# A change to a kernel

A Trainium2 kernel in Tile. Each change is traced through the code before it is run; then its result is given, and at the end why.

## The inputs

From the reference program:

~~~python
D_MODEL = 1024
BATCH = 1
SEQ = 256
DEPTH = 1
N_MEM = 256
D_FF = 2816
NORM_EPS = 1e-6
NEG_INF = -1e30
FORCE_SCORE = 1e4
NSA_HEADS = 8
NSA_GROUPS = 2
NSA_HPG = NSA_HEADS // NSA_GROUPS
NSA_HEAD_DIM = 64
CMP_BLOCK = 32
CMP_STRIDE = 16
CMP_HIDDEN = 256
SEL_BLOCK = 64
SEL_TOPK = 16
WINDOW = 512
WIN_QBLOCK = 128
SEL_QCHUNK = 16
REL_BUCKETS = 32
REL_MAX_DIST = 128
DN_HEADS = 4
DN_HEAD_DIM = 128
DN_CONV = 4
DN_CHUNK = 64
X_HEADS = 4
X_HEAD_DIM = 128
N_BRANCH = 3
NSA_Q = NSA_HEADS * NSA_HEAD_DIM
NSA_KV = NSA_GROUPS * NSA_HEAD_DIM
DN_W = DN_HEADS * DN_HEAD_DIM
X_W = X_HEADS * X_HEAD_DIM
IN_SPLITS = (NSA_Q, 6 * NSA_KV, 3 * NSA_HEADS, 3 * DN_W, DN_HEADS, DN_HEADS, DN_W, X_W)
IN_WIDTH = NSA_Q + 6 * NSA_KV + 3 * NSA_HEADS + 3 * DN_W + 2 * DN_HEADS + DN_W + X_W
DEPTH_2 = 2
D_CONV = D_MODEL // 2
D_POOL = D_MODEL // 2
CONV_K = 31
POOL_WINDOWS = (2, 4, 8, 16)
N_POOL_GROUPS = len(POOL_WINDOWS)
POOL_GROUP = D_POOL // N_POOL_GROUPS
N_BRANCHES = 2
def setup_inputs(seed=0):
    out = dict(first_inputs(seed))
    for name, value in second_inputs(seed + 1).items():
        if name != "x":
            out[name + "_2"] = value
    return out
def setup_inputs(seed=0):
    import zlib
    import numpy as np
    out = dict(_drawn_inputs(seed))
    spreads = {}
    factors = {'ffn1_pre_norm': 2.872,
     'ffn1_post_norm': 4.124,
     'cmp_pos_k': 8.0,
     'dn_out_norm': 3.703,
     'mem_norm': 8.0,
     'mix_post_norm': 4.019,
     'ffn2_pre_norm': 4.852,
     'ffn2_post_norm': 6.469,
     'mixer_norm_g_2': 5.493,
     'b_ada_2': 3.068,
     'conv_b_2': 8.0,
     'conv_ln_g_2': 8.0,
     'conv_ln_b_2': 8.0,
     'b_conv_out_2': 8.0,
     'pool_scale_2': 3.626,
     'ffn_norm_g_2': 3.329,
     'b_router_group_2': 8.0,
     'b_router_expert_2': 8.0}
    for name, (base, spread) in spreads.items():
        noise = np.random.default_rng([zlib.crc32(name.encode()), seed]).standard_normal(out[name].shape)
        drawn = base * np.exp(spread * noise) if base else spread * noise
        out[name] = jnp.asarray(drawn.astype(out[name].dtype))
    for name, factor in factors.items():
        out[name] = (out[name] * factor).astype(out[name].dtype)
    return out
~~~

## The kernel

This version passes the check below. Parts that the changes do not touch are left out, as marked.

~~~python
import ml_dtypes
import numpy as np
from collections import deque
from contextlib import ExitStack
import concourse.bass as bass
import concourse.bacc as bacc
import concourse.tile as tile
from concourse import mybir
from concourse.bass_utils import run_bass_kernel_spmd
F32 = mybir.dt.float32
F32R = mybir.dt.float32r
BF16 = mybir.dt.bfloat16
AF = mybir.ActivationFunctionType
ALU = mybir.AluOpType
AX = mybir.AxisListType
PSUM = bass.MemoryType.PSUM
T = 256
KD = 8
EPS = 1e-6
def fm(v):
    return np.ascontiguousarray(np.asarray(v).reshape(-1, 128).T)
def blocks(w, order):
    w = np.asarray(w)
    kc, nc_ = w.shape[0] // 128, w.shape[1] // 128
    w4 = w.reshape(kc, 128, nc_, 128).transpose(0, 2, 1, 3)
    ks = [o[0] for o in order]
    ns = [o[1] for o in order]
    b = w4[ks, ns]
    return np.ascontiguousarray(b.reshape(-1, 16, 128, 128).transpose(0, 2, 1, 3).reshape(-1, 128, 2048))
def order_nk(kc, nc_):
    return [(k, n) for n in range(nc_) for k in range(kc)]
def order_kn(kc, nc_):
    return [(k, n) for k in range(kc) for n in range(nc_)]
class Packer:
    def __init__(self):
        self.parts = []
        self.off = {}
        self.width = 0
    def add(self, name, arr):
        arr = np.asarray(arr)
        arr = arr.reshape(arr.shape[0], -1)
        if arr.shape[0] < 128:
            arr = np.concatenate([arr, np.zeros((128 - arr.shape[0], arr.shape[1]), np.float32)], 0)
        self.off[name] = (self.width, arr.shape[1])
        self.parts.append(arr)
        self.width += arr.shape[1]
    def array(self):
        return np.ascontiguousarray(np.concatenate(self.parts, 1).astype(np.float32, copy=False))
def pack_ffn(w_gate, w_up, w_down):
    wg = np.asarray(w_gate)
    both = np.concatenate([wg, np.asarray(w_up)], 1)
    nh = wg.shape[1] // 128
    order = []
    for j in range(nh):
        order += [(k, j) for k in range(KD)] + [(k, nh + j) for k in range(KD)]
    return blocks(both, order), blocks(w_down, order_kn(nh, KD))
def bucket(dist):
    exact = 16
    d = np.maximum(dist, 1).astype(np.float32)
    lb = exact + (np.log(d / np.float32(exact)) / np.float32(np.log(128 / exact)) * np.float32(16)).astype(np.int32)
    return np.where(dist < exact, dist, np.minimum(lb, 31))
# ... lines 62 to 66 left out
    same = (i[:, None] // 64) == (i[None, :] // 64)
# ... lines 68 to 91 left out
DN_SCALE = 128 ** -0.5
CAP = 32
NE = 128 // CAP
MR = 9
YL = 1
ME = 4
SH = 6
GM = 15
RC = 2
GS = 16
PL = 2
LN = ()
LP = 0
WE = 0
OFF = {'ffn1': 2, 'ffn2': 2}
WA, WB, WL, WR = 20, 14, 14, 20
SM = 2
SG = 0
W_IN_DN = 1304
def pack(inp):
    I = {n: np.asarray(v) for n, v in inp.items()}
# ... lines 113 to 120 left out
    for f in ("ffn1", "ffn2"):
        d[f + "_gu"], d[f + "_dn"] = pack_ffn(I[f + "_w_gate"][0], I[f + "_w_up"][0], I[f + "_w_down"][0])
    d["xT"] = np.ascontiguousarray(I["x"][0].T.reshape(KD, 128, T).transpose(1, 0, 2))
    d["memT"] = np.ascontiguousarray(I["mem"][0].T.reshape(KD, 128, T).transpose(1, 0, 2))
    w = I["w_in"][0]
    cols = []
    dn = W_IN_DN
    for base_c in (dn + 512, dn, dn + 1024):
        cols.append(np.arange(base_c, base_c + 512))
    kv = lambda i, gg: np.arange(512 + i * 128 + gg * 64, 512 + i * 128 + gg * 64 + 64)
    for i in (0, 1):
        for gg in (0, 1):
            cols += [kv(i, gg), kv(i, gg)]
    for i in (2, 4):
        cols.append(np.arange(512 + i * 128, 512 + i * 128 + 128))
    for c in range(4):
        cols += [np.arange(c * 64, c * 64 + 64), np.arange((4 + c) * 64, (4 + c) * 64 + 64)]
    cols.append(np.arange(3360, 3872))
    cols.append(np.arange(2848, 3360))
    cols = np.concatenate(cols)
    wp = w[:, cols]
# ... lines 142 to 144 left out
    wt = w[:, tk]
    d["wtok"] = np.ascontiguousarray(wt.reshape(2, 4, 128, 288).transpose(0, 2, 1, 3).reshape(2, 128, 1152))
    mkv = I["w_mem_kv"][0]
    d["memk"] = blocks(mkv[:, 0:512], order_nk(KD, 4))
    d["memv"] = np.ascontiguousarray(mkv[:, 512:1024].reshape(2, 4, 128, 512).transpose(0, 2, 1, 3).reshape(2, 128, 2048))
    d["wbg"] = blocks(I["w_branch_gate"][0], order_nk(KD, 24))
    for n in ("nsa", "dn", "mem"):
# ... lines 152 to 157 left out
    for n in ("k", "v"):
        w1 = I[f"cmp_{n}_w1"][0]
        d["cw1" + n] = np.ascontiguousarray(w1.reshape(2, 8, 128, 256).transpose(0, 2, 1, 3).reshape(2, 128, 2048))
        w2 = I[f"cmp_{n}_w2"][0].reshape(2, 128, 64).transpose(1, 0, 2)
        if n == "k":
            w2 = np.concatenate([w2, w2], 2)
        mix.add("cw2" + n, w2)
        pos = I["cmp_pos_" + n][0].reshape(16, 2, 64)
        mix.add("pos" + n, pos.transpose(1, 2, 0).reshape(128, 16))
    mix.add("rel", np.concatenate([I["rel_bias"], np.full((1, 8), -1e30, np.float32)], 0))
    cw = I["dn_conv_w"][0]
    cw = np.concatenate([cw[:, 512:1024], cw[:, 0:512], cw[:, 1024:1536]], 1)
    mix.add("dnw", cw.reshape(4, 12, 128).transpose(2, 1, 0))
    mix.add("alog", np.broadcast_to(I["dn_a_log"][0], (128, 4)))
    mix.add("dtb", np.broadcast_to(I["dn_dt_bias"][0], (128, 4)))
    mix.add("dn_out_norm", I["dn_out_norm"][0].reshape(128, 1))
    l2 = g["l2"]
    i = np.arange(128)
# ... lines 176 to 180 left out
    ic = np.zeros((4, 16), np.float32)
    for gi, wd in enumerate((2, 4, 8, 16)):
        ic[gi] = 1.0 / np.minimum(np.arange(1, 17), wd)
    l2.add("icount", np.broadcast_to(ic, (128, 4, 16)))
    base.add("c", fm(I["c_2"][0]))
    for l in range(2):
# ... lines 187 to 189 left out
        for n in ("conv_b", "conv_ln_g", "conv_ln_b", "b_conv_out", "pool_scale"):
            l2.add(f"{n}{l}", fm(q(n)))
        l2.add(f"conv_w{l}", q("conv_w").reshape(31, 4, 128).transpose(2, 1, 0))
        l2.add(f"wr{l}", np.concatenate([q("w_router_group"), q("w_router_expert")], 1).reshape(KD, 128, 36).transpose(1, 0, 2))
        l2.add(f"br{l}", np.broadcast_to(np.concatenate([q("b_router_group"), q("b_router_expert")]), (128, 36)))
        wa = q("w_ada").reshape(KD, 128, 3, 4, 512).transpose(2, 0, 1, 3, 4)
        d[f"ada{l}"] = np.ascontiguousarray(wa.reshape(24, 128, 2048))
        w = q("w_in")
        o = np.concatenate([np.concatenate([np.arange(512 + c * 128, 640 + c * 128), np.arange(c * 128, c * 128 + 128)]) for c in range(4)]
                           + [np.arange(1024, 3584)])
        d[f"pin{l}"] = blocks(w[:, o], order_nk(KD, 28))
        d[f"pco{l}"] = blocks(q("w_conv_out"), order_nk(4, KD))
        pw = q("pool_w").reshape(4, 128, 2, 128).transpose(1, 0, 2, 3)
        d[f"ppw{l}"] = np.ascontiguousarray(pw.reshape(128, 1024))
        d[f"pout{l}"] = blocks(q("w_out"), order_nk(KD, KD))
        gu = np.concatenate([q("w_expert_gate"), q("w_expert_up")], 2)
        d[f"egu{l}"] = np.ascontiguousarray(gu.reshape(32, 2, 4, 128, 512).transpose(0, 1, 3, 2, 4).reshape(32, 2, 128, 2048))
        d[f"edn{l}"] = np.ascontiguousarray(q("w_expert_down").reshape(32, 2, 128, 1024).transpose(0, 2, 1, 3).reshape(32, 128, 2048))
    for n, p in g.items():
        d["c_" + n] = p.array() if n not in ("mixb", "l2b") else p.array().astype(ml_dtypes.bfloat16)
    return d, {n: p.off for n, p in g.items()}
class Split:
    def __init__(self, body, raw, hw, eng):
        self.b, self.raw, self.hw, self.eng = body, raw, hw, eng
        self.parts = [None, None]
    def __getitem__(self, i):
        if self.parts[i] is None:
            b, hw = self.b, self.hw
            hi = b.hl.tile([128, 1024], F32R, name="hi", tag="hi", bufs=b.nhl)
            lo = b.hl.tile([128, 1024], F32R, name="lo", tag="lo", bufs=b.nhl)
            src = self.raw[:, i * hw:(i + 1) * hw]
            b.nc.scalar.copy(hi[:, 0:hw], src)
            b.nsplit += 1
            eng = b.nc.gpsimd if b.share and b.nsplit % b.share == 0 else self.eng
            eng.tensor_tensor(lo[:, 0:hw], src, hi[:, 0:hw].bitcast(F32), ALU.subtract)
            self.parts[i] = (hi, lo)
        return self.parts[i]
class Sums:
    def __init__(self, body, n, name, preload=None, keepwarm=0):
        self.b, self.n, self.i, self.name, self.pre = body, n, 0, name, preload
        self.ss = body.psw([128, T], name=name)
        self.keepwarm = keepwarm
    def add(self, x):
        b = self.b
        sq = b.wk.tile([128, T], F32, name="sq", tag=b.sq[0], bufs=b.sq[1])
        b.nc.scalar.activation(sq, x, AF.Square)
        self.last = b.nc.tensor.matmul(self.ss, lhsT=b.C("ones"), rhs=sq, start=self.i == 0, stop=self.i == self.n - 1)
        self.i += 1
        if self.i == self.pre:
            b.preload(AF.Sqrt, sq)
    def step(self, k, x):
        self.add(x)
        if self.i == self.n:
            if self.keepwarm:
                self.b.warm(self.keepwarm, self.last)
            self.r = self.b.rsq(self.ss, 1024, self.name + "r")
class Body:
    def __init__(self, tc, a, off, es, ring=4, hl=3):
# ... lines 248 to 250 left out
        self.cp = es.enter_context(tc.tile_pool(name="const", bufs=1))
        self.ring = es.enter_context(tc.tile_pool(name="ring", bufs=ring))
# ... lines 253 to 256 left out
        self.keep = es.enter_context(tc.tile_pool(name="keep", bufs=1))
        self.dram = es.enter_context(tc.tile_pool(name="dram", bufs=1, space=bass.MemoryType.DRAM))
        self.tiles = {}
        self.load_consts("base", self.cp)
        self.x = self.keep.tile([128, KD, T], F32, name="x")
        for k in range(0, KD, 2):
            nc.sync.dma_start(self.x[:, k:k + 2, :], a["xT"][:, k:k + 2, :])
        zf = self.keep.tile([128, 1], F32, name="zf")
        nc.vector.memset(zf, 0.0)
        self.zr = self.keep.tile([128, 1], F32R, name="zr")
        nc.vector.tensor_copy(self.zr, zf)
    def load_consts(self, grp, pool):
        w = sum(x[1] for x in self.off[grp].values())
        t = pool.tile([128, w], self.a["c_" + grp].dtype, name="c_" + grp, bufs=1)
        self.nc.scalar.dma_start(t, self.a["c_" + grp])
        for n, (o, ww) in self.off[grp].items():
            self.tiles[n] = t[:, o:o + ww]
    def phase(self, name, es, n1=6, nw=4, sq=("sq", 2)):
        self.sq = sq
        self.wk = es.enter_context(self.tc.tile_pool(name=name, bufs=2, reuse_waits="tile"))
        self.ps = es.enter_context(self.tc.tile_pool(name=name + "ps", bufs=1, space=PSUM, reuse_waits="tile"))
        self.n1 = n1
        self.nw = nw
    def C(self, name, i=None, n=1):
        t = self.tiles[name]
        return t if i is None else t[:, i:i + n]
    S = C
    def load(self, ap, w=2048, queue=None):
        pool = self.seq.popleft()
        self.seq.append(pool)
        t = pool.tile([128, 2048], F32, name="raw", tag="raw")
        (queue or self.nc.sync).dma_start(t[:, 0:w], ap)
        return t
    def split(self, raw, w=2048, eng=None):
        return Split(self, raw, w // 2, eng or self.loeng)
    def early(self, ap):
        self.first = self.wslot(ap)
        self.first[0], self.first[1]
    def wslot(self, ap, eng=None):
        return self.split(self.load(ap), eng=eng)
    def mm3(self, out, w, b, x, k, start, stop):
        nc = self.nc
        hi, lo = w[b // 8]
        b = b % 8
        xh, xl = x
        wh, wl = hi[:, b * 128:(b + 1) * 128], lo[:, b * 128:(b + 1) * 128]
        nc.tensor.matmul(out, lhsT=wh, rhs=xh[:, k, :], start=start, stop=False)
        nc.tensor.matmul(out, lhsT=wh, rhs=xl[:, k, :], start=False, stop=False)
        nc.tensor.matmul(out, lhsT=wl, rhs=xh[:, k, :], start=False, stop=stop)
    def mm3t(self, out, w, k, n, x, tt, start, stop):
        nc = self.nc
        hi, lo = w
        xh, xl = x
        tk = slice(tt * 128, tt * 128 + 128)
        c = slice(k[1] * n, k[1] * n + n)
        k = k[0]
        nc.tensor.matmul(out, lhsT=xh[:, k, tk], rhs=hi[:, c], start=start, stop=False)
        nc.tensor.matmul(out, lhsT=xh[:, k, tk], rhs=lo[:, c], start=False, stop=False)
        nc.tensor.matmul(out, lhsT=xl[:, k, tk], rhs=hi[:, c], start=False, stop=stop)
    def psw(self, shape, name="w", dt=F32):
        return self.ps.tile(shape, dt, name=name, tag="w", bufs=self.nw)
    def xsplit(self, src, hi, lo):
        nc = self.nc
        nc.scalar.copy(hi, src)
        nc.vector.tensor_tensor(lo, src, hi.bitcast(F32), ALU.subtract)
    def rsq(self, ss_ps, n, name, eps="eps", pool=None):
        nc = self.nc
        s = self.t1([128, T], name + "s")
        r = (pool or self.keep).tile([128, T], F32, name=name, tag="rr", bufs=1)
        nc.scalar.activation(s, ss_ps, AF.Sqrt, bias=self.C(eps), scale=1.0 / n)
        nc.vector.reciprocal(r, s)
        return r
    def sumsq(self, chunks, name):
        st = Sums(self, len(chunks), name)
        for c in chunks:
            st.add(c)
        return st.ss
    def normed(self, x, gain, r):
        nc = self.nc
        uh = self.b1.tile([128, KD, T], F32R, name="uh", tag="uh")
        ul = self.b1.tile([128, KD, T], F32R, name="ul", tag="ul")
        for k in range(KD):
            u = self.t1([128, T], "u")
            nc.vector.scalar_tensor_tensor(u, x[:, k, :], self.S(gain, k), r, ALU.mult, ALU.mult)
            self.xsplit(u, uh[:, k, :], ul[:, k, :])
        return uh, ul
    def scaled(self, gain):
        nc = self.nc
        uh = self.b1.tile([128, KD, T], F32R, name="uh", tag="uh")
        ul = self.b1.tile([128, KD, T], F32R, name="ul", tag="ul")
        def step(k, x):
            nc.scalar.activation(uh[:, k, :], x, AF.Copy, scale=self.S(gain, k))
            nc.vector.scalar_tensor_tensor(ul[:, k, :], x, self.S(gain, k), uh[:, k, :].bitcast(F32), ALU.mult, ALU.subtract)
        return (uh, ul), step
    def postnorm(self, x, h, ss, gain, name, steps=()):
        nc = self.nc
        r = self.rsq(ss, 1024, name + "r")
        for k in range(KD):
            t = self.t1([128, T], "t")
            nc.vector.scalar_tensor_tensor(t, h[k], self.S(gain, k), r, ALU.mult, ALU.mult)
            (nc.vector if k % 3 == 2 else nc.gpsimd).tensor_tensor(x[:, k, :], t, x[:, k, :], ALU.add)
            for f in steps:
                f(k, x[:, k, :])
    def preload(self, func, dep):
        d = self.wk.tile([128, 1], F32, name="pre", tag="pre", bufs=2)
        self.nc.scalar.activation(d, dep[:, 0:1], func, scale=0.0, bias=self.C("eps"))
    def half(self, name):
        t = self.keep.tile([128, KD], F32, name="half_" + name)
        self.nc.vector.tensor_scalar(t, self.C(name), 0.5, None, ALU.mult)
        self.tiles["half_" + name] = t
        return "half_" + name
    def accs(self):
        return [self.ps.tile([128, 2, T], F32, name=f"acc{i}", tag=f"acc{i}") for i in range(4)]
    def warm(self, n, *after):
        with ExitStack() as es:
            for i in after:
                es.enter_context(self.tc.issue_after(i.ins))
            ps = self.psw([128, 512], "warm")
            for _ in range(n):
                self.nc.tensor.matmul(ps, lhsT=self.zr.to_broadcast([128, 128]), rhs=self.zr.to_broadcast([128, 512]), start=True, stop=True)
    def zero_banks(self, acc):
        for t in acc:
            self.zero(t.rearrange("p a b -> p (a b)"))
    def ffn(self, x, name, u, r, steps, side=None, extra=9):
        with ExitStack() as es:
            self.extra_ring(es, extra)
            self.phase(name, es)
            return self.ffn_body(x, name, u, r, steps, side)
    def ffn_body(self, x, name, u, r, steps, side, mid=None, gap=None):
        nc, a = self.nc, self.a
        self.psw([128, 512], "w")
        acc = self.accs()
        NH = a[name + "_gu"].shape[0]
# ... lines 390 to 394 left out
        def down(jj, acts, st=None):
# ... lines 396 to 409 left out
        for j in range(NH):
# ... lines 411 to 416 left out
            gr = self.wk.tile([128, 2, T], F32, name="gr", tag="gr", bufs=2)
# ... lines 418 to 422 left out
            ah = self.wk.tile([128, 1, T], F32R, name="ah", tag="ah", bufs=5)
            al = self.wk.tile([128, 1, T], F32R, name="al", tag="al", bufs=5)
# ... lines 425 to 439 left out
        for _ in side:
            pass
        self.share = 0
        st = Sums(self, KD, name + "qss", preload=2)
# ... lines 444 to 450 left out
    def dense(self, w, b0, x, out, kn=KD):
        for k in range(kn):
            self.mm3(out, w, b0 + k, x, k, k == 0, k == kn - 1)
    def mem_load(self, es):
        p = self.mp = es.enter_context(self.tc.tile_pool(name="memx", bufs=1, reuse_waits="tile"))
        self.memx = p.tile([128, KD, T], F32, name="memx")
        self.nc.sync.dma_start(self.memx, self.a["memT"])
    def mem_norm(self):
        nc = self.nc
        p, m = self.mp, self.memx
        r = self.rsq(self.sumsq([m[:, k, :] for k in range(KD)], "mss"), 1024, "mr", pool=p)
        mh = p.tile([128, KD, T], F32R, name="mh")
        ml = p.tile([128, KD, T], F32R, name="ml")
        for k in range(KD):
            u = self.t1([128, T], "u")
            nc.vector.scalar_tensor_tensor(u, m[:, k, :], self.C("mem_norm", k), r, ALU.mult, ALU.mult)
            self.xsplit(u, mh[:, k, :], ml[:, k, :])
        self.memn = (mh, ml)
    def mem_k(self):
        nc, a = self.nc, self.a
        self.mK = self.b1.tile([128, 4, T], F32, name="mK")
        self.mV = self.b1.tile([128, 2, 512], F32, name="mV")
        for sl in range(2):
            w = self.wslot(a["memk"][sl])
            for i in range(2):
                ps = self.psw([128, T], name="mk")
                self.dense(w, i * KD, self.memn, ps)
                nc.scalar.copy(self.mK[:, sl * 2 + i, :], ps)
    def mem_v(self):
        nc, a = self.nc, self.a
        ws = [self.wslot(a["memv"][sl]) for sl in range(2)]
        ps = [self.psw([128, 512], name="mv") for _ in range(2)]
        for k in range(KD):
            for tt in range(2):
                self.mm3t(ps[tt], ws[k // 4][(k % 4) // 2], (k, k % 2), 512, self.memn, tt, k == 0, k == KD - 1)
        for tt in range(2):
            nc.scalar.copy(self.mV[:, tt, :], ps[tt])
    def pc(self, shape, name, dt=F32):
        return self.ps.tile(shape, dt, name=name, tag="c", bufs=3)
    def e1(self, shape, name, dt=F32):
        return self.wk.tile(shape, dt, name=name, tag="e1", bufs=3)
    def pn(self, shape, name, dt=F32):
        return self.ps.tile(shape, dt, name=name, tag="n", bufs=2)
    def m4(self, shape, name, dt=F32):
        return self.wk.tile(shape, dt, name=name, tag="m4", bufs=6)
    def m2(self, shape, name, dt=F32):
        return self.wk.tile(shape, dt, name=name, tag="m2", bufs=4)
    def t4(self, shape, name, dt=F32):
        return self.wk.tile(shape, dt, name=name, tag="t4", bufs=self.n4)
    def t2(self, shape, name, dt=F32):
        return self.wk.tile(shape, dt, name=name, tag="t2", bufs=self.n2)
    def t1(self, shape, name, dt=F32):
        return self.wk.tile(shape, dt, name=name, tag="t1", bufs=self.n1)
    def tr(self, out, in_, ident=None):
        n = in_.shape[0]
        return self.nc.tensor.transpose(out, in_, self.C("ident")[0:n, 0:n])
    def mixer(self, x, r, steps, dbg=None):
        with ExitStack() as es:
            self.phase("mixer", es, nw=3, sq=("g1", 2))
            self.load_consts("mix", self.wk)
            self.load_consts("mixb", self.wk)
            self.n4, self.n2, self.n1 = 8, 7, 3
            self.mixer_body(x, r, steps, dbg)
    def mixer_body(self, x, r, steps, dbg):
        nc, a, C = self.nc, self.a, self.C
        u = self.normed(x, "mix_pre_norm", r)
        uh, ul = u
        wk = self.wk
        def small(shape, name):
            return wk.tile(shape, F32, name=name, bufs=1)
        ws = [self.split(self.load(a["wtok"][s], 1152), 1152) for s in range(2)]
        V = small([128, 2, 256], "V")
        gab = small([128, 2, 32], "gab")
        ps = [self.psw([128, 288], name="tok") for _ in range(2)]
# ... lines 525 to 533 left out
        sg = small([128, 2, 28], "sgate")
# ... lines 535 to 563 left out
        def wchunk(ci, name):
            sl = ci // 2
            if sl not in wslots:
                wslots[sl] = self.wslot(win[sl])
            ps = self.psw([128, T], name=name)
            self.dense(wslots[sl], (ci % 2) * KD, u, ps)
            return ps
# ... lines 571 to 589 left out
        nc.scalar.activation(r8, ss, AF.Sqrt, bias=C("eps4")[0:8, :], scale=1.0)
# ... lines 591 to 625 left out
        XT, X, MT = [None] * 2, [None] * 2, [None] * 2
        for tt in range(2):
# ... lines 628 to 647 left out
            ET = self.t2([128, 4, 128], "ET")
            nc.scalar.activation(ET, pd, AF.Exp)
            EI = self.t2([128, 4, 128], "EI")
# ... lines 651 to 675 left out
        for s in (2, 4, 8, 16, 32):
            for tt in range(2):
# ... lines 678 to 680 left out
                Y = self.t2([128, 4, 128], "Y")
# ... lines 682 to 738 left out
        dr = self.dram.tile([8, 384], F32, name="reld")
        nc.scalar.dma_start(dr, relr)
        Tb = [self.m4([128, 4, 256], "Tb") for _ in range(2)]
        for h2 in range(4):
            G = self.m2([128, 2, 256], "G")
# ... lines 744 to 751 left out
        for vi, n in enumerate("kv"):
            F = self.m2([128, 16, 32], "F")
# ... lines 754 to 830 left out
        for c in range(4):
            po = self.pn([128, T], "po")
            for tt in range(2):
# ... lines 834 to 852 left out
                mx = self.wk.tile([128, 2, 2], F32, name="mx", tag="mx", bufs=3)
                sm = self.wk.tile([128, 2, 2], F32, name="sm", tag="sm", bufs=3)
# ... lines 855 to 867 left out
                PT = []
# ... lines 869 to 893 left out
        for h in range(4):
            ps = wchunk(22 + h, "mq")
            qm = self.wk.tile([128, T], F32, name="qm", tag="qm", bufs=3)
# ... lines 897 to 900 left out
            mx = self.wk.tile([128, 2], F32, name="mmx", tag="mmx", bufs=2)
            sm = self.wk.tile([128, 2], F32, name="msm", tag="msm", bufs=2)
            nc.vector.tensor_reduce(mx, pl, AX.X, ALU.max, negate=True)
            nc.vector.tensor_scalar(mx, mx, DN_SCALE, None, ALU.mult)
            P = self.m2([128, 2, 256], "Pm")
# ... lines 906 to 914 left out
            PT = self.m2([128, 2, 256], "PTm")
# ... lines 916 to 928 left out
        ro = self.t1([4, T], "ro")
        nc.scalar.activation(ro, pso, AF.Sqrt, bias=C("eps")[0:4, :], scale=1.0 / 128)
        nc.vector.reciprocal(ro, ro)
        for h in range(4):
            ps = wchunk(26 + h, "zc")
            t = self.wk.tile([128, T], F32, name="zt", tag="g1", bufs=2)
# ... lines 935 to 949 left out
        def gates(bi):
            G = [self.wk.tile([128, 4, T], F32, name="G", tag="G", bufs=4) for _ in range(2)]
            for c2 in range(4):
                w = self.wslot(a["wbg"][bi * 4 + c2])
                for i in range(2):
                    ps = self.psw([128, T], name="bg")
                    self.dense(w, i * KD, u, ps)
                    nc.scalar.activation(G[c2 // 2][:, (c2 % 2) * 2 + i, :], ps, AF.Tanh, scale=0.5)
            return G
        def branch(n, G, xs):
            for sl in range(2):
                wb = self.wslot(a["wb_" + n][sl])
                for i in range(4):
                    ps = self.psw([128, T], name="br")
                    self.dense(wb, i * 4, xs, ps, 4)
                    t = G[sl][:, i, :]
                    nc.vector.scalar_tensor_tensor(t, t, 1.0, ps, ALU.add, ALU.mult)
                    yield sl, i, t
        G0 = gates(0)
        G2 = gates(2)
        for _ in branch("nsa", G0, (nh, nl)):
# ... lines 971 to 986 left out
        st = Sums(self, KD, "mqss", preload=2)
# ... lines 988 to 1001 left out
    def ada(self, l):
        nc, a, C = self.nc, self.a, self.C
        ca = self.keep.tile([128, KD], F32, name=f"ca{l}")
        nc.scalar.activation(ca, C("c"), AF.Silu)
        mod = self.keep.tile([128, 48], F32, name=f"mod{l}")
        for r in range(3):
            acc = self.wk.tile([128, 2048], F32, name="adaacc", tag="adaacc", bufs=1)
# ... lines 1009 to 1021 left out
            row = self.wk.tile([128, 512], F32, name="row", tag="row", bufs=1)
# ... lines 1023 to 1027 left out
            if r == 2:
                nc.vector.tensor_tensor(mod, mod, C(f"b_ada{l}"), ALU.add)
                A = self.keep.tile([128, 16], F32, name=f"modA{l}")
# ... lines 1031 to 1034 left out
    def extra_ring(self, es, n, name="ringx"):
        p = es.enter_context(self.tc.tile_pool(name=name, bufs=n, reuse_waits="tile"))
        self.seq.extend([p] * n)
        def drop():
            self.seq = deque(q for q in self.seq if q is not p)
        es.callback(drop)
        return p
    def mixer2(self, x, l, r, dbg=None):
        with ExitStack() as es:
            self.soon = es.enter_context(self.tc.tile_pool(name=f"l{l}early", bufs=2, reuse_waits="tile"))
            self.phase(f"l{l}mix", es, n1=4, nw=3)
            self.hl = self.wk
            self.loeng = self.nc.gpsimd
            self.mixer2_body(x, l, r, dbg)
            self.loeng = self.nc.vector
    def x4(self, shape, name):
        return self.ps.tile(shape, F32, name=name, tag="x4", bufs=4)
    def mixer2_body(self, x, l, r, dbg):
        nc, a, C, wk = self.nc, self.a, self.C, self.wk
        uh = self.lay.tile([128, KD, T], F32R, name="uh", tag="uh", bufs=1)
        ul = wk.tile([128, KD, T], F32R, name="ul", tag="ul", bufs=1)
        u = (uh, ul)
        slots = {}
        def slot(i):
            if i not in slots:
                slots[i] = self.split(self.pre.pop(i, None) or self.load(a[f"pin{l}"][i]))
            return slots[i]
        def chunk(ci, name, alloc=self.psw):
            slot(ci // 2)
            ps = alloc([128, T], name)
            self.dense(slots[ci // 2], (ci % 2) * KD, u, ps)
            return ps
# ... lines 1067 to 1077 left out
        vp = self.soon.tile([128, 4, 30 + T], F32, name="vp", tag="vp", bufs=1)
        nc.gpsimd.memset(vp[:, :, 0:30], 0.0)
        acc = self.soon.tile([128, 4, T], F32, name="cacc", tag="cacc", bufs=1)
        b2 = self.t1([128, 4], "b2")
        nc.vector.tensor_scalar(b2, C(f"conv_b{l}"), 2.0, None, ALU.mult)
        mu = self.ps.tile([128, T], F32, name="mu", tag="pl")
        def conv():
            for c in range(4):
                nc.vector.tensor_scalar(acc[:, c, :], vp[:, c, 0:T], C(f"conv_w{l}", c * 31), b2[:, c:c + 1], ALU.mult, ALU.add)
                for i in range(1, 31):
                    nc.vector.scalar_tensor_tensor(acc[:, c, :], vp[:, c, i:i + T], C(f"conv_w{l}", c * 31 + i), acc[:, c, :], ALU.mult, ALU.add)
                    if i % 7 == 0:
                        yield
# ... lines 1091 to 1099 left out
        def mean():
            for _ in cv:
                pass
            for c in range(4):
                nc.tensor.matmul(mu, lhsT=C("ones"), rhs=acc[:, c, :], start=c == 0, stop=c == 3)
        def spread():
            ss = self.psw([128, T], "vss")
            for c in range(4):
                nc.vector.scalar_tensor_tensor(acc[:, c, :], mu, -1.0 / 512, acc[:, c, :], ALU.mult, ALU.add)
                sq = wk.tile([128, T], F32, name="sq", tag="sq", bufs=2)
                nc.scalar.activation(sq, acc[:, c, :], AF.Square)
                nc.tensor.matmul(ss, lhsT=C("ones"), rhs=sq, start=c == 0, stop=c == 3)
            return ss
        for ci in range(16):
# ... lines 1114 to 1118 left out
            t = self.soon.tile([128, T], F32, name="gt", tag="gt", bufs=16)
# ... lines 1120 to 1131 left out
        ch = self.soon.tile([128, 4, T], F32R, name="ch", tag="vp", bufs=1)
        cl = self.soon.tile([128, 4, T], F32R, name="cl", bufs=1)
        def norm():
            if PL & 1:
                self.preload(AF.Sqrt, t)
            r = self.rsq(ss, 512, "lr", "eps4")
            if PL & 2:
                self.preload(AF.Silu, r)
            for c in range(4):
                nc.vector.scalar_tensor_tensor(acc[:, c, :], acc[:, c, :], C(f"conv_ln_g{l}", c), r, ALU.mult, ALU.mult)
                nc.scalar.activation(acc[:, c, :], acc[:, c, :], AF.Silu, bias=C(f"conv_ln_b{l}", c))
                self.xsplit(acc[:, c, :], ch[:, c, :], cl[:, c, :])
                if c in LN:
                    yield
        plh = [self.soon.tile([128, T], F32R, name="plh", tag="plh", bufs=4) for _ in range(4)]
        pll = [self.soon.tile([128, T], F32R, name="pll", tag="pll", bufs=4) for _ in range(4)]
# ... lines 1148 to 1151 left out
        for g in (3, 2, 1, 0):
            ps = chunk(8 + g, "pool")
            up = wk.tile([128, 16 + T], F32, name="up", tag="up", bufs=2)
# ... lines 1155 to 1164 left out
            for j in range(g + 1):
                n = wk.tile([128, 16 + T], F32, name="sp", tag="sp", bufs=2)
# ... lines 1167 to 1176 left out
        mh = self.lay.tile([128, KD, T], F32R, name="mh", tag="uh", bufs=1)
        ml = wk.tile([128, KD, T], F32R, name="ml", tag="ul", bufs=1)
# ... lines 1179 to 1196 left out
        rp = self.ps.tile([128, 2, 36], F32, name="rp", tag="pl")
        self.zero(rp.rearrange("p a b -> p (a b)"))
        xt = [[self.x4([128, 4, 128], "xt") for _ in range(2)] for _ in range(2)]
        s4 = self.lay.tile([128, 2, 3], F32, name="s4")
        def sums(n):
            q, c = {3: (0, slice(0, 512)), 6: (1, slice(0, 384)), 7: (2, slice(384, 512))}[n]
            for tt in range(2):
                j = self.psw([128, 512], "sqx")[:, c]
                nc.scalar.activation(j, xt[tt][n // 4].rearrange("p a b -> p (a b)")[:, c], AF.Square, accum_out=s4[:, tt, q:q + 1])
            if q == 0:
                self.preload(AF.Sqrt, j)
        def route(n):
            for tt in range(2):
                tk = slice(tt * 128, tt * 128 + 128)
                turned = self.tr(xt[tt][n // 4][:, n % 4, :], x[:, n, tk])
            for tt in range(2):
                tk = slice(tt * 128, tt * 128 + 128)
                routed = nc.tensor.matmul(rp[:, tt, :], lhsT=x[:, n, tk], rhs=self.wra[:, n * 36:n * 36 + 36], start=False, stop=n == KD - 1 and tt == 1)
            self.routed = turned, routed
            if n in (3, 6, 7):
                sums(n)
# ... lines 1218 to 1229 left out
    def router_consts(self, l):
        nc, C = self.nc, self.C
        self.wra = C(f"wr{l}")
        ps = self.psw([128, 36], "crow")
        for k in range(KD):
            nc.tensor.matmul(ps, lhsT=C(f"mod{l}", 24 + k).to_broadcast([128, 128]), rhs=self.wra[:, k * 36:k * 36 + 36],
                             start=k == 0, stop=k == KD - 1)
        self.crow = self.lay.tile([128, 36], F32, name="crow")
        nc.vector.tensor_tensor(self.crow, ps, C(f"br{l}"), ALU.add)
        w = self.wra.rearrange("p (k n) -> p k n", n=36)
        nc.vector.tensor_tensor(w, w, C(f"modA{l}", 8, 8).unsqueeze(2).to_broadcast([128, KD, 36]), ALU.mult)
    def router(self, rp, xt, s4, l):
        nc, C = self.nc, self.C
        self.uid = 0
        def sm(shape, name=None, dt=F32):
            self.uid += 1
            return self.lay.tile(shape, dt, name=name or f"r{self.uid}")
        def b(v, n):
            return v.unsqueeze(len(v.shape)).to_broadcast(list(v.shape) + [n])
        r = sm([128, 2])
        nc.vector.tensor_reduce(r, s4, AX.X, ALU.add)
        nc.scalar.activation(r, r, AF.Sqrt, bias=C("eps"), scale=1.0 / 1024)
# ... lines 1252 to 1255 left out
        xn = self.lay.tile([128, 2, 1024], F32, name="xn", tag="uh", bufs=1)
# ... lines 1257 to 1277 left out
        def groups():
            gm = sm([128, 2])
            nc.vector.tensor_reduce(gm, gl, AX.X, ALU.max)
            yield
            ohg = yield from first(gl, gm, 4)
            yield
            dg, eg, pg = sm([128, 2, 4]), sm([128, 2, 4]), sm([128, 2])
            nc.vector.tensor_tensor(dg, gl, b(gm, 4), ALU.subtract)
            nc.scalar.activation(eg, dg, AF.Exp)
            return ohg, eg, pg
# ... lines 1288 to 1302 left out
        def run(name, g):
            done[name] = yield from g
# ... lines 1305 to 1320 left out
        def rest():
# ... lines 1322 to 1341 left out
            self.cmi = self.lay.tile([128, 1], mybir.dt.int32, name="cmi")
# ... lines 1343 to 1345 left out
    def zero(self, ap):
        self.nc.tensor.matmul(ap, lhsT=self.zr.to_broadcast([128, 128]), rhs=self.zr.to_broadcast([128, ap.shape[1]]), start=True, stop=False)
    def onehots(self, p):
        S = [self.lay.tile([128, NE, CAP], F32, name="S", tag="S", bufs=4) for _ in range(2)]
        for tt in range(2):
            self.nc.vector.tensor_tensor(S[tt], self.pos[:, tt, NE * p:NE * p + NE].unsqueeze(2).to_broadcast([128, NE, CAP]),
                                         self.C("iota1").unsqueeze(1).to_broadcast([128, NE, CAP]), ALU.is_equal)
        return S
    def moe(self, x, l, nxt, st):
        with ExitStack() as es:
            base = list(self.seq)
            m = [self.extra_ring(es, n, f"ringm{n}") for n in (ME, MR - ME)]
            o = list(self.seq)[len(base):]
            self.seq = deque(base[:-4] + o[:ME] + base[-4:] + o[ME:])
            self.mring = m
            self.phase(f"l{l}moe", es, n1=3, sq=("t1", 3))
            return self.moe_body(x, l, nxt, st)
    def moe_body(self, x, l, nxt, st):
        nc, a, C, wk = self.nc, self.a, self.C, self.wk
        pos = self.pos
        sh = C(f"mod{l}")[:, 24:32]
        def gather(p):
            S = self.onehots(p) if p else self.S0
            X = []
            for q in range(4):
                ps = self.psw([128, 2, 128], "ga")
                Xq = wk.tile([128, 2, 128], F32, name="Xe", tag="Xe", bufs=4)
                for i in range(2):
                    n = 2 * q + i
                    d = slice(n * 128, n * 128 + 128)
                    for tt in range(2):
                        nc.tensor.matmul(ps[:, i, :], lhsT=self.xn[tt][:, d], rhs=S[tt], start=tt == 0, stop=tt == 1)
# ... lines 1378 to 1380 left out
                    else:
                        nc.vector.tensor_scalar(Xq[:, i, :], ps[:, i, :], A, s, ALU.mult, ALU.add)
                X.append(Xq)
            return [t.rearrange("p e c -> p (e c)") for t in S], X
        def up(p):
            S, X = gather(p)
            ws = [[None, None] for _ in range(NE)]
            for hf in range(2):
                for e in range(NE):
                    ws[e][hf] = self.load(a[f"egu{l}"][NE * p + e, hf])
            pg_ = self.psw([128, 512], "gu")
            for k in range(KD):
                for e in range(NE):
                    nc.tensor.matmul(pg_[e * CAP:e * CAP + CAP], lhsT=X[k // 2][:, k % 2, e * CAP:e * CAP + CAP],
                                     rhs=ws[e][k // 4][:, (k % 4) * 512:(k % 4) * 512 + 512], start=k == 0, stop=k == KD - 1)
            if p == 0:
                self.route_rest()
            pt = self.psw([128, 256 + NE], "sT")
            for tt in range(2):
                self.tr(pt[:, tt * 128:tt * 128 + 128], S[tt])
            for tt in range(2):
                nc.tensor.matmul(pt[:, 256:256 + NE], lhsT=S[tt], rhs=self.cov[:, tt, NE * p:NE * p + NE], start=tt == 0, stop=tt == 1)
            ST = wk.tile([128, T], F32R, name="ST", tag="ST", bufs=2)
            nc.scalar.copy(ST, pt[:, 0:256])
            cw = wk.tile([128, 1], F32, name="cw", tag="cw", bufs=3)
            for e in range(NE):
                nc.vector.tensor_copy(cw[e * CAP:e * CAP + CAP], pt[e * CAP:e * CAP + CAP, 256 + e:257 + e])
            sg = self.t1([128, T], "sg")
            nc.scalar.activation(sg, pg_[:, 0:256], AF.Silu)
            ac = self.t1([128, T], "ac")
            nc.vector.tensor_tensor(ac, sg, pg_[:, 256:512], ALU.mult)
            return ST, cw, ac
        def dn(p, ST, cw, ac):
            wd = [self.load(a[f"edn{l}"][NE * p + e]) for e in range(NE)]
            pt = self.psw([128, 2, 128], "aT")
            for kk in range(2):
                self.tr(pt[:, kk, :], ac[:, kk * 128:kk * 128 + 128])
            aT = self.t1([128, 2, 128], "aT")
            nc.vector.tensor_copy(aT, pt)
            yy = []
            for hf in range(2):
                ps = self.psw([128, 512], "y")
                for kk in range(2):
                    for e in range(NE):
                        nc.tensor.matmul(ps[e * CAP:e * CAP + CAP], lhsT=aT[:, kk, e * CAP:e * CAP + CAP],
                                         rhs=wd[e][:, kk * 1024 + hf * 512:kk * 1024 + hf * 512 + 512], start=kk == 0, stop=kk == 1)
                yh = wk.tile([128, 512], F32R, name="yh", tag="yh", bufs=2)
                yl = wk.tile([128, 512], F32R, name="yl", tag="yl", bufs=YL)
                nc.scalar.activation(yh, ps, AF.Copy, scale=cw)
                nc.vector.scalar_tensor_tensor(yl, ps, cw, yh.bitcast(F32), ALU.mult, ALU.subtract)
                yy.append((yh, yl))
            return ST, yy
        def scat(p, ST, yy):
            for n in range(KD):
                o = acc[n // 2][:, n % 2, :]
                yh, yl = yy[n // 4]
                c = slice((n % 4) * 128, (n % 4) * 128 + 128)
                nc.tensor.matmul(o, lhsT=yh[:, c], rhs=ST, start=False, stop=False)
                nc.tensor.matmul(o, lhsT=yl[:, c], rhs=ST, start=False, stop=p == NP - 1 and n % 2 == 1)
        NP = 32 // NE
        q = None
        for p in range(NP):
            r1 = up(p)
            if p == 0:
                acc = self.accs()
                for t in acc:
                    self.zero(t.rearrange("p a b -> p (a b)"))
            if q is not None:
                scat(p - 1, *dn(p - 1, *q))
            q = r1
        last = dn(NP - 1, *q)
        m = [q for q in self.seq if q in self.mring]
# ... lines 1453 to 1458 left out
        scat(NP - 1, *last)
        st = self.sums("lss", keepwarm=WL if nxt is not None else 0)
        for n in range(KD):
            nc.vector.scalar_tensor_tensor(x[:, n, :], acc[n // 2][:, n % 2, :], C(f"mod{l}", 40 + n), x[:, n, :], ALU.mult, ALU.add)
            st.step(n, x[:, n, :])
        return st.r
    def sums(self, name, keepwarm=0):
        return Sums(self, KD, name, keepwarm=keepwarm)
    def overflow(self, x, l):
        nc, a, C, wk = self.nc, self.a, self.C, self.wk
        rv = nc.values_load(self.cmi[0:1, 0:1], min_val=0, max_val=512)
        with self.tc.If(rv > CAP):
            h = self.mring[0].tile([128, 2048], F32, name="raw", tag="raw").rearrange("p (n t) -> p n t", n=KD)
            for n in range(KD):
                ps = self.psw([128, T], "ovt")
                for tt in range(2):
                    d = slice(n * 128, n * 128 + 128)
                    self.tr(ps[:, tt * 128:tt * 128 + 128], self.xn[tt][:, d])
                nc.vector.tensor_scalar(h[:, n, :], ps, C(f"modA{l}", 8 + n), C(f"mod{l}", 24 + n), ALU.mult, ALU.add)
            ov = wk.tile([128, 2, 32], F32, name="ov", bufs=1)
            nc.vector.tensor_scalar(ov, self.pos, CAP + 0.5, None, ALU.is_gt)
            nc.vector.tensor_tensor(ov, ov, self.cov, ALU.mult)
            for e in range(32):
                wg = [self.load(a[f"egu{l}"][e, hf], queue=nc.gpsimd) for hf in range(2)]
                wd = self.load(a[f"edn{l}"][e], queue=nc.gpsimd)
                pr_ = self.psw([128, T], "ovr")
                for tt in range(2):
                    nc.tensor.matmul(pr_[:, tt * 128:tt * 128 + 128], lhsT=ov[:, tt, e:e + 1].to_broadcast([128, 128]),
                                     rhs=C("ident"), start=True, stop=True)
                ro = self.t1([128, T], "ovrow")
                nc.vector.tensor_copy(ro, pr_)
                at = []
                for j in range(2):
                    pu = self.psw([128, 2, T], "ovu")
                    for gu in range(2):
                        for k in range(KD):
                            c0 = (k % 4) * 512 + gu * 256 + j * 128
                            nc.tensor.matmul(pu[:, gu, :], lhsT=wg[k // 4][:, c0:c0 + 128], rhs=h[:, k, :], start=k == 0, stop=k == KD - 1)
                    sg = self.t1([128, T], "ovs")
                    nc.scalar.activation(sg, pu[:, 0, :], AF.Silu)
                    nc.vector.tensor_tensor(sg, sg, ro, ALU.mult)
                    ac = wk.tile([128, 512], F32, name="ova", tag="yh", bufs=2)[:, 0:T]
                    nc.vector.tensor_tensor(ac, sg, pu[:, 1, :], ALU.mult)
                    at.append(ac)
                for n in range(KD):
                    py = self.psw([128, T], "ovy")
                    for j in range(2):
                        nc.tensor.matmul(py, lhsT=wd[:, j * 1024 + n * 128:j * 1024 + n * 128 + 128], rhs=at[j], start=j == 0, stop=j == 1)
                    nc.vector.scalar_tensor_tensor(x[:, n, :], py, C(f"mod{l}", 40 + n), x[:, n, :], ALU.mult, ALU.add)
    def final(self, x, r, out):
        nc, C = self.nc, self.C
        with ExitStack() as es:
            self.phase("final", es)
            for k in range(KD):
                o = self.t1([128, T], "fo")
                nc.vector.scalar_tensor_tensor(o, x[:, k, :], C("final", k), r, ALU.mult, ALU.mult)
                nc.sync.dma_start(out[:, k, :], o)
    def layers(self, x, r, ls=(0, 1), extra=9):
        with ExitStack() as es:
            p = es.enter_context(self.tc.tile_pool(name="l2c", bufs=1, reuse_waits="tile"))
# ... lines 1519 to 1522 left out
            def prefetch(l, n):
                for i in range(n):
                    self.pre[i] = self.load(self.a[f"pin{l}"][i])
            for l in ls:
                with ExitStack() as e2:
                    self.lay = e2.enter_context(self.tc.tile_pool(name=f"lay{l}", bufs=1, reuse_waits="tile"))
# ... lines 1529 to 1531 left out
def body(tc, a, off, out):
    nc = tc.nc
    with ExitStack() as es:
        B = Body(tc, a, off, es)
        x = B.x
        def to_ffn(name):
            B.u, f = B.scaled(name + "_pre_norm")
            B.st = B.sums(name + "p")
            return f, B.st.step
        def to_next():
            B.st = B.sums("nss", keepwarm=WB)
            return (B.st.step,)
        with ExitStack() as e1:
            B.b1 = e1.enter_context(tc.tile_pool(name="b1", bufs=1))
            B.hl = e1.enter_context(tc.tile_pool(name="hl", bufs=1))
# ... lines 1547 to 1560 left out
def kernel(**inputs):
# ... lines 1562 to 1564 left out
    for n, arr in d.items():
        arrays[f"in_{n}_dram"] = arr
        aps[n] = nc.dram_tensor(f"in_{n}_dram", arr.shape, mybir.dt.from_np(arr.dtype), kind="ExternalInput").ap()
    out = nc.dram_tensor("out_0_dram", (128, KD, T), F32, kind="ExternalOutput").ap()
# ... lines 1569 to 1574 left out
~~~

## The check

Each version is built for the chip and then run in the instruction-level simulator with its race detector on. The run must end, and the outputs must be finite and agree with the reference within bounds. A version can fail by a data race, a semaphore race, a deadlock, NaN or inf, wrong values, a read of memory that it has not written, or a refusal by the build. The simulator fills memory that was never written with NaN and refuses most reads of bytes that still belong to an earlier tile. Tile gives a tile its slot at its first write; tiles of one tag take their slots in the order in which the code first writes them, while other ready work may be reordered; a deadlock over slots is found when the kernel is built.

## Change 1, to the kernel above

~~~diff
--- before.py
+++ after.py
@@ -93,7 +93,8 @@
 CAP = 32
 NE = 128 // CAP
 MR = 9
-YL = 1
+YL = 2
+YH = 4
 ME = 4
 SH = 6
 GM = 15
@@ -204,7 +205,7 @@
         d[f"pout{l}"] = blocks(q("w_out"), order_nk(KD, KD))
         gu = np.concatenate([q("w_expert_gate"), q("w_expert_up")], 2)
         d[f"egu{l}"] = np.ascontiguousarray(gu.reshape(32, 2, 4, 128, 512).transpose(0, 1, 3, 2, 4).reshape(32, 2, 128, 2048))
-        d[f"edn{l}"] = np.ascontiguousarray(q("w_expert_down").reshape(32, 2, 128, 1024).transpose(0, 2, 1, 3).reshape(32, 128, 2048))
+        d[f"edn{l}"] = np.ascontiguousarray(q("w_expert_down").reshape(8, 4, 2, 128, 4, 256).transpose(0, 4, 3, 1, 2, 5).reshape(8, 4, 128, 2048))
     for n, p in g.items():
         d["c_" + n] = p.array() if n not in ("mixb", "l2b") else p.array().astype(ml_dtypes.bfloat16)
     return d, {n: p.off for n, p in g.items()}
@@ -1411,32 +1412,36 @@
             nc.vector.tensor_tensor(ac, sg, pg_[:, 256:512], ALU.mult)
             return ST, cw, ac
         def dn(p, ST, cw, ac):
-            wd = [self.load(a[f"edn{l}"][NE * p + e]) for e in range(NE)]
+            wd = [self.load(a[f"edn{l}"][p, q]) for q in range(4)]
             pt = self.psw([128, 2, 128], "aT")
             for kk in range(2):
                 self.tr(pt[:, kk, :], ac[:, kk * 128:kk * 128 + 128])
             aT = self.t1([128, 2, 128], "aT")
             nc.vector.tensor_copy(aT, pt)
-            yy = []
-            for hf in range(2):
-                ps = self.psw([128, 512], "y")
+            yield
+            for q in range(4):
+                ps = self.psw([128, 256], "y")
                 for kk in range(2):
                     for e in range(NE):
+                        c = (e * 2 + kk) * 256
                         nc.tensor.matmul(ps[e * CAP:e * CAP + CAP], lhsT=aT[:, kk, e * CAP:e * CAP + CAP],
-                                         rhs=wd[e][:, kk * 1024 + hf * 512:kk * 1024 + hf * 512 + 512], start=kk == 0, stop=kk == 1)
-                yh = wk.tile([128, 512], F32R, name="yh", tag="yh", bufs=2)
-                yl = wk.tile([128, 512], F32R, name="yl", tag="yl", bufs=YL)
+                                         rhs=wd[q][:, c:c + 256], start=kk == 0, stop=kk == 1)
+                yh = wk.tile([128, 256], F32R, name="yh", tag="yh", bufs=YH)
+                yl = wk.tile([128, 256], F32R, name="yl", tag="yl", bufs=YL)
                 nc.scalar.activation(yh, ps, AF.Copy, scale=cw)
                 nc.vector.scalar_tensor_tensor(yl, ps, cw, yh.bitcast(F32), ALU.mult, ALU.subtract)
-                yy.append((yh, yl))
-            return ST, yy
-        def scat(p, ST, yy):
-            for n in range(KD):
-                o = acc[n // 2][:, n % 2, :]
-                yh, yl = yy[n // 4]
-                c = slice((n % 4) * 128, (n % 4) * 128 + 128)
+                if q > 0:
+                    scat(p, q - 1, ST, *prev)
+                    yield q - 1
+                prev = yh, yl
+            scat(p, 3, ST, *prev)
+            yield 3
+        def scat(p, q, ST, yh, yl):
+            for i in range(2):
+                o = acc[q][:, i, :]
+                c = slice(i * 128, i * 128 + 128)
                 nc.tensor.matmul(o, lhsT=yh[:, c], rhs=ST, start=False, stop=False)
-                nc.tensor.matmul(o, lhsT=yl[:, c], rhs=ST, start=False, stop=p == NP - 1 and n % 2 == 1)
+                nc.tensor.matmul(o, lhsT=yl[:, c], rhs=ST, start=False, stop=p == NP - 1 and i == 1)
         NP = 32 // NE
         q = None
         for p in range(NP):
@@ -1446,9 +1451,12 @@
                 for t in acc:
                     self.zero(t.rearrange("p a b -> p (a b)"))
             if q is not None:
-                scat(p - 1, *dn(p - 1, *q))
+                for _ in dn(p - 1, *q):
+                    pass
             q = r1
+        self.preload(AF.Sqrt, q[2])
         last = dn(NP - 1, *q)
+        next(last)
         m = [q for q in self.seq if q in self.mring]
         self.seq = deque(q for q in self.seq if q not in self.mring)
         if nxt is not None:
@@ -1456,11 +1464,11 @@
         rest, self.seq = self.seq, deque(q for q in m if q is self.mring[1])
         self.overflow(x, l)
         self.seq = rest
-        scat(NP - 1, *last)
         st = self.sums("lss", keepwarm=WL if nxt is not None else 0)
-        for n in range(KD):
-            nc.vector.scalar_tensor_tensor(x[:, n, :], acc[n // 2][:, n % 2, :], C(f"mod{l}", 40 + n), x[:, n, :], ALU.mult, ALU.add)
-            st.step(n, x[:, n, :])
+        for q in last:
+            for n in (2 * q, 2 * q + 1):
+                nc.vector.scalar_tensor_tensor(x[:, n, :], acc[q][:, n % 2, :], C(f"mod{l}", 40 + n), x[:, n, :], ALU.mult, ALU.add)
+                st.step(n, x[:, n, :])
         return st.r
     def sums(self, name, keepwarm=0):
         return Sums(self, KD, name, keepwarm=keepwarm)
@@ -1480,12 +1488,13 @@
             nc.vector.tensor_tensor(ov, ov, self.cov, ALU.mult)
             for e in range(32):
                 wg = [self.load(a[f"egu{l}"][e, hf], queue=nc.gpsimd) for hf in range(2)]
-                wd = self.load(a[f"edn{l}"][e], queue=nc.gpsimd)
+                c = e % 4 * 512
+                wd = self.load(a[f"edn{l}"][e // 4, :, :, c:c + 512].rearrange("q d c -> d q c"), queue=nc.gpsimd)
                 pr_ = self.psw([128, T], "ovr")
                 for tt in range(2):
                     nc.tensor.matmul(pr_[:, tt * 128:tt * 128 + 128], lhsT=ov[:, tt, e:e + 1].to_broadcast([128, 128]),
                                      rhs=C("ident"), start=True, stop=True)
-                ro = self.t1([128, T], "ovrow")
+                ro = wk.tile([128, T], F32, name="ovrow", tag="Xe", bufs=4)
                 nc.vector.tensor_copy(ro, pr_)
                 at = []
                 for j in range(2):
@@ -1494,16 +1503,16 @@
                         for k in range(KD):
                             c0 = (k % 4) * 512 + gu * 256 + j * 128
                             nc.tensor.matmul(pu[:, gu, :], lhsT=wg[k // 4][:, c0:c0 + 128], rhs=h[:, k, :], start=k == 0, stop=k == KD - 1)
-                    sg = self.t1([128, T], "ovs")
+                    sg = wk.tile([128, T], F32, name="ovs", tag="Xe", bufs=4)
                     nc.scalar.activation(sg, pu[:, 0, :], AF.Silu)
                     nc.vector.tensor_tensor(sg, sg, ro, ALU.mult)
-                    ac = wk.tile([128, 512], F32, name="ova", tag="yh", bufs=2)[:, 0:T]
+                    ac = wk.tile([128, T], F32, name="ova", tag="Xe", bufs=4)
                     nc.vector.tensor_tensor(ac, sg, pu[:, 1, :], ALU.mult)
                     at.append(ac)
                 for n in range(KD):
                     py = self.psw([128, T], "ovy")
                     for j in range(2):
-                        nc.tensor.matmul(py, lhsT=wd[:, j * 1024 + n * 128:j * 1024 + n * 128 + 128], rhs=at[j], start=j == 0, stop=j == 1)
+                        nc.tensor.matmul(py, lhsT=wd[:, n // 2 * 512 + j * 256 + n % 2 * 128:][:, 0:128], rhs=at[j], start=j == 0, stop=j == 1)
                     nc.vector.scalar_tensor_tensor(x[:, n, :], py, C(f"mod{l}", 40 + n), x[:, n, :], ALU.mult, ALU.add)
     def final(self, x, r, out):
         nc, C = self.nc, self.C
~~~

### Trace

1. Hunks, in order.
- Constants: `YL` 1 to 2, new `YH = 4`; slot counts of tags yl, yh.
- `pack`: `edn` becomes shape (8, 4, 128, 2048).
- `dn`: now a generator; `wd` indexed `[p, q]`; four PSUM tiles `y` [128, 256], tag w; yh, yl are [128, 256]; `scat` handles one `acc[q]` and is called inside.
- Loop over p: drains the generator; `preload(AF.Sqrt, q[2])` (tag pre); `next(last)` before `overflow`.
- Tail: `y` matmuls and scatter of the last group move after `overflow`, interleaved with the `x` update and `st.step`.
- `overflow`: new strided `wd` load; `ro`, `sg`, `ac` move to tag Xe, `bufs=4`; new `lhsT` index.

2. Layout of `edn`. The old reshape (32, 2, 128, 1024) reads as expert, kk, row d, column. The new reshape (8, 4, 2, 128, 4, 256) is (p, e, kk, d, q, c); transpose (0, 4, 3, 1, 2, 5) gives (p, q, d, e, kk, c). Free offset is e*512 + kk*256 + c. `dn` uses `c = (e * 2 + kk) * 256`: e=0, kk=0 gives 0; e=1, kk=1 gives 768; e=3, kk=1 gives 1792, ending at 2048. It matches. Block q holds output columns 256q to 256q+255, and `acc[q][:, i, :]` takes chunk n = 2q+i, as the tail reads with `acc[q][:, n % 2, :]`.

3. PSUM groups in `dn`. With CAP = 32 each expert writes its own 32-partition quadrant, and `start=kk == 0` clears bits only for that bank and quadrant, as the Trainium skill's page PSUM — Partial Sum Buffer states; kk=1 then accumulates. `acc[q]` is still started by `zero` and stopped at `p == NP - 1 and i == 1`, once per bank. The groups stay intact.

4. yh and yl slots. q=0 writes yl0, q=1 writes yl1 then `scat(0)` frees yl0, q=2 writes yl2 into that slot, then `scat(1)`. At most two are live at a write, so `YL = 2` suffices; yh has 4. Bytes per partition: yh was 2 x 2048 and is 4 x 1024; yl was 2048 and is 2 x 1024. No growth, apart from tag pre.

5. Tag w in the tail (`nw` = 4 by default in `phase`). `self.sums("lss")` creates `ss`, first written at `st.step(0)`, after y0, y1 and `scat(0)`. It then holds one slot; y2, y3 and `warm` rotate through three, each `y` freed by the `yh`/`yl` evacuation, which needs only PE work issued earlier. `last` yields 0, 1, 2, 3 after `next(last)` consumed the bare `yield`, so n runs 0 to 7 and `st.r` is set at the eighth step. No cycle here.

6. Tag t1 (`n1=3`, also used by `sq`). At `next(last)` the live tiles are `aT`, with `ac` of group 7 ending at the two transposes and the preload read. `aT` now lives across the `If` until the q=3 matmuls. In the tail `sq` tiles use the other two slots; each is freed by its `ss` matmul. `overflow` no longer takes t1, since `ro` and `sg` moved. The preload writes a [128, 1] tile from `ac[:, 0:1]`, written by `nc.vector.tensor_tensor(ac, ...)` in `up(7)`. This closes.

7. Tag Xe in `overflow`, four slots. The `Xq` tiles of `gather(7)` are last read by the `pg_` matmuls, before the `If`. Per expert the writes are ro, sg0, ac0, sg1, ac1: five tiles. At the write of sg1 the live ones are ro, ac0, sg1, with sg0 dead after `tensor_tensor(ac, sg, pu...)`. At the write of ac1, `ro` has had its last read in `tensor_tensor(sg, sg, ro, ...)` for j=1, earlier on VectorE, and sg0 is dead too. Under free-slot allocation or under strict rotation (fifth tile takes ro's slot) the wait is met. Under strict rotation expert 1's `ro` then needs sg0's slot, long free. Sizes agree: [128, 2, 128] and [128, 256] fp32 are both 1024 bytes.

8. Ring slots across the `If`. The four `wd` tiles of group 7 are loaded before `overflow` and read only after it; before the change they were consumed first. Does `overflow` still find slots? It needs `h` from `mring[0]` (ME = 4 slots) and three loads per expert from `mring[1]` (5 slots). With B base entries the sequence is base[:-4], four ring0, four base, five ring1, length B+9. The phase issues 8 x 8 + 8 x 4 = 96 loads, so `wd` of group 7 are loads 92 to 95. If all four fell on ring0, `h` would starve; if three or more fell on ring1, two slots could not hold `wg[0]`, `wg[1]` plus progress comfortably. B and the rotation at entry depend on lines left out, so the position cannot be fixed. Taking B = 4 from `ring=4`, length 13, 92 mod 13 = 1 gives positions 1, 2, 3, 4: three ring0, one base. That leaves `h` exactly one slot and ring1 entirely free. Correction to the worry above: even two free ring1 slots would progress, since `wd` is read only after both `wg` are done.

9. The new `wd` load in `overflow`. Source `edn[e // 4, :, :, c:c + 512]` is [4, 128, 512], rearranged to [128, 4, 512]; the DRAM side carries the stride, with 2 KiB contiguous runs. The destination in `load` is `t[:, 0:2048]`, two-dimensional, with an equal count, 128 x 2048. Element order per partition is q*512 + kk*256 + c, and `n // 2 * 512 + j * 256 + n % 2 * 128` gives 0 for n=0, j=0; 896 for n=3, j=1; 1920 for n=7, j=1, ending at 2048. The index is right. Whether a [128, 2048] destination may be paired with a [128, 4, 512] source, the Trainium skill does not say; each run divides the destination row exactly, and dtypes match. Descriptor count is 512 runs, small. The `If` body is built regardless of `rv`, so a refusal would show at build.

10. Order on `x`. `overflow` adds to `x` before the tail update and before `st.step`, as traced, so the sums see the complete value. `cw` (3 slots) and `ST` (2 slots) of group 7 were written in `up(7)` and have no later writer of their tags.

11. Weighing. Indices, accumulation flags and slot counts on printed lines all hold. Two exposures remain, neither shown to fail: the rank mismatch of the DMA in step 9 (a build refusal) and ring occupancy in step 8 (a slot deadlock at build). The riskiest new access is the read of `aT` and `wd` after the `If`; it is closed by moving `ro` and `sg` to `tag="Xe"` and by the one free ring0 slot under B = 4. The forecast is a pass.

Verdict before the run: it passes the check (chance of passing: 66 in 100).

### Result

The version passed the check.

## Why change 1 passed

A near version deadlocked:

~~~text
DeadlockException: Deadlock detected!
Tile ovrow_12498 (needed by I-12452, BassTileConditionalBlock from kernel.py::1478) is waiting for a slot of tag 't1' of pool 'l0moe' (bufs=3); only 1 of that tag's slots is held (by aT_12424), but this control-flow block can't start until as many are free as its body uses.
Tile raw_15963 (needed by I-15964, InstDMACopy from kernel.py::289) is waiting for a slot of tag 'raw' (without tag= or offset=, a tile's tag is its name) of pool 'ringx' (bufs=9); all of that tag's slots are held by raw_12413, raw_12428, raw_12430, raw_12432, raw_12434, raw_12436, raw_15723, raw_15804, raw_15882.
[cut]
~~~

From that version to this one:

~~~diff
--- before.py
+++ after.py
@@ -1495,5 +1495,5 @@
                     nc.tensor.matmul(pr_[:, tt * 128:tt * 128 + 128], lhsT=ov[:, tt, e:e + 1].to_broadcast([128, 128]),
                                      rhs=C("ident"), start=True, stop=True)
-                ro = self.t1([128, T], "ovrow")
+                ro = wk.tile([128, T], F32, name="ovrow", tag="Xe", bufs=4)
                 nc.vector.tensor_copy(ro, pr_)
                 at = []
@@ -1504,8 +1504,8 @@
                             c0 = (k % 4) * 512 + gu * 256 + j * 128
                             nc.tensor.matmul(pu[:, gu, :], lhsT=wg[k // 4][:, c0:c0 + 128], rhs=h[:, k, :], start=k == 0, stop=k == KD - 1)
-                    sg = self.t1([128, T], "ovs")
+                    sg = wk.tile([128, T], F32, name="ovs", tag="Xe", bufs=4)
                     nc.scalar.activation(sg, pu[:, 0, :], AF.Silu)
                     nc.vector.tensor_tensor(sg, sg, ro, ALU.mult)
-                    ac = wk.tile([128, T], F32, name="ova", tag="yh", bufs=YH)
+                    ac = wk.tile([128, T], F32, name="ova", tag="Xe", bufs=4)
                     nc.vector.tensor_tensor(ac, sg, pu[:, 1, :], ALU.mult)
                     at.append(ac)
~~~

The weak place is the `tc.If` block in `overflow`. After `next(last)`, `aT = self.t1([128, 2, 128], "aT")` holds one of three `t1` slots until the `y` matmuls, now traced after the block.

The deciding rule comes from the near version's message. A control-flow block "can't start until as many are free as its body uses". There the body still took `ovrow` and `ovs` from `t1`. Two free slots were not enough, although only `ro` and one `sg` need be live together. `aT_12424` could not be released first, likely because its readers write `y` tiles of tag `w`, which the code writes after the block's own `w` tiles. The `ringx` wait is likely a consequence.

Both hunks remove `t1` from the body: `ro` and `sg` now use `tag="Xe", bufs=4`. All four `Xe` slots can be free at entry, since the `Xq` tiles of `gather(7)` are last read by the `pg_` matmuls in `up`. Whether moving `ac` off `yh` was needed is not run.

The same `self.t1` lines stood in the passing kernel. There `last = dn(NP - 1, *q)` was a plain call that traced every read of `aT` ahead of the block. The pass settles nothing about the chip.

The trace in hindsight. The forecast was right. Step 6 decided it: `aT` lives across the `If`, and `overflow` no longer takes `t1`.

Step 8 is false at "even two free ring1 slots would progress". By the message's rule the block waits for as many slots as its body uses, likely all five; two free `t1` slots of three deadlocked.

Steps 8 and 11 rested on a guess, "B = 4". The message shows `ringx` with nine slots, so B is likely 13: length 22, 92 mod 22 = 4, positions 4 to 7, all base entries.

The result settles both open doubts for the build: the rearranged `wd` load is accepted and the rings do not deadlock.

To carry over. When a change makes a tile live across a `tc.If` block and the tile cannot be released first, list every tag the block's body allocates and check that the held tile shares none of them, or leaves as many of that tag's slots free as the body uses. Counting only the tiles live at once inside the body is not enough, since the block waits at entry for as many slots as its body uses.
